# A change to a kernel

A Trainium2 kernel in raw Bass. Each change is traced through the code before it is run; then its result is given, and at the end why.

## The inputs

From the reference program:

~~~python
D_MODEL = 2048
BATCH = 1
SEQ = 256
DEPTH = 2
HEAD_DIM = 128
DIL_CONFIGS = ((128, 1), (512, 4), (2048, 16))
N_GROUPS_A = len(DIL_CONFIGS)
HEADS_PER_GROUP_A = 8
WIDTH_A = HEADS_PER_GROUP_A * HEAD_DIM
N_HEADS_B = D_MODEL // HEAD_DIM
WIDTH_B = N_HEADS_B * HEAD_DIM
ROT_DIM = HEAD_DIM // 4
ROPE_THETA = 500000.0
D_FF = ((8 * D_MODEL + 3 * 256 - 1) // (3 * 256)) * 256
BLOCK = 128
N_A_LAYERS = DEPTH // 2
N_B_LAYERS = DEPTH - N_A_LAYERS
EPS = 1e-6
NEG_INF = -1e30
kernel_name = 'yoco_dilated_fox_hybrid'
_drawn_inputs = setup_inputs
def setup_inputs(seed: int = 0) -> dict:
    key = jax.random.key(seed)
    ks = jax.random.split(key, 24)
    def nrm(k, shape, scale):
        return jax.random.normal(k, shape, jnp.float32) * scale
    def gain(k, shape):
        return 1.0 + 0.02 * jax.random.normal(k, shape, jnp.float32)
    d = D_MODEL
    return {
        'x': nrm(ks[0], (BATCH, SEQ, d), 1.0),
        'c': nrm(ks[1], (BATCH, d), 1.0),
        'w_ada': nrm(ks[2], (DEPTH, d, 6 * d), 0.5 * d ** -0.5),
        'b_ada': nrm(ks[3], (DEPTH, 6 * d), 0.02),
        'g_norm_attn': gain(ks[4], (DEPTH, d)),
        'g_norm_ffn': gain(ks[5], (DEPTH, d)),
        'w_qkv_a': nrm(ks[6], (N_A_LAYERS, d, 3 * N_GROUPS_A * WIDTH_A), d ** -0.5),
        'g_qk_a': gain(ks[7], (N_A_LAYERS, 2, N_GROUPS_A, HEAD_DIM)),
        'w_o_a': nrm(ks[8], (N_A_LAYERS, WIDTH_A, d), WIDTH_A ** -0.5),
        'w_ada_kv': nrm(ks[9], (d, 2 * d), 0.5 * d ** -0.5),
        'b_ada_kv': nrm(ks[10], (2 * d,), 0.02),
        'g_norm_kv': gain(ks[11], (d,)),
        'w_kv': nrm(ks[12], (d, 2 * WIDTH_B), d ** -0.5),
        'g_k_b': gain(ks[13], (HEAD_DIM,)),
        'w_f': nrm(ks[14], (d, N_HEADS_B), 0.5 * d ** -0.5),
        'b_f': jax.random.uniform(ks[15], (N_HEADS_B,), jnp.float32, 1.0, 5.0),
        'w_q_b': nrm(ks[16], (N_B_LAYERS, d, WIDTH_B), d ** -0.5),
        'g_q_b': gain(ks[17], (N_B_LAYERS, HEAD_DIM)),
        'w_o_b': nrm(ks[18], (N_B_LAYERS, WIDTH_B, d), WIDTH_B ** -0.5),
        'w_ffn_in': nrm(ks[19], (DEPTH, d, 2 * D_FF), d ** -0.5),
        'w_ffn_out': nrm(ks[20], (DEPTH, D_FF, d), D_FF ** -0.5),
    }
def setup_inputs(seed=0):
    import zlib
    import numpy as np
    out = dict(_drawn_inputs(seed))
    spreads = {}
    factors = {'g_norm_attn': 8.0,
     'g_norm_ffn': 6.483,
     'g_qk_a': 8.0,
     'b_ada_kv': 8.0,
     'g_norm_kv': 8.0,
     'g_k_b': 8.0,
     'w_f': 6.469,
     'g_q_b': 8.0}
    for name, (base, spread) in spreads.items():
        noise = np.random.default_rng([zlib.crc32(name.encode()), seed]).standard_normal(out[name].shape)
        drawn = base * np.exp(spread * noise) if base else spread * noise
        out[name] = jnp.asarray(drawn.astype(out[name].dtype))
    for name, factor in factors.items():
        out[name] = (out[name] * factor).astype(out[name].dtype)
    return out
~~~

## The kernel

This version passes the check below. Parts that the changes do not touch are left out, as marked.

~~~python
from contextlib import ExitStack, contextmanager
import concourse.bass as bass
from concourse import mybir
P = 128
SEQ, D = 256, 2048
RT = SEQ // P
KT = D // P
CW = 512
GK = 2
RAW = 8
SPLIT = 4
ADA = 4
# ... lines 13 to 20 left out
FJ = D_FF // CW
FFN_OUT_KT = CW // P
NC = D // CW
CG = KT // GK
ADA_BLOCKS_LAYER = 6 * D // ADA_W
HALF = CG // 2
# ... lines 27 to 35 left out
    def step(self, k=1):
        self.n += k
        return self.value()
# ... lines 39 to 49 left out
def build(nc, x, c, w_ada, b_ada, g_norm_attn, g_norm_ffn, w_qkv_a, g_qk_a, w_o_a, w_ada_kv, b_ada_kv, g_norm_kv,
# ... lines 51 to 55 left out
    with ExitStack() as ctx:
        def sb(name, shape, dt=f32):
            return ctx.enter_context(nc.sbuf_tensor(name, shape, dt))
        def sem(name):
            return ctx.enter_context(nc.semaphore(name))
        raw = sb("raw", [P, RAW, GK, CW])
        w_hi = sb("w_hi", [P, SPLIT, GK, CW], f32r)
        w_lo = sb("w_lo", [P, SPLIT, GK, CW], f32r)
        h_hi = sb("h_hi", [P, KT, SEQ], f32r)
        h_lo = sb("h_lo", [P, KT, SEQ], f32r)
        m_hi = sb("m_hi", [P, FFN_OUT_KT, SEQ], f32r)
        m_lo = sb("m_lo", [P, FFN_OUT_KT, SEQ], f32r)
        ada = sb("ada", [P, ADA, ADA_W])
        acc = sb("acc", [P, ADA_W])
        arena = sb("arena", [P, 72 * 256])
        ident = sb("ident", [P, P])
        tri_ones = sb("tri_ones", [P, 2 * P])
        caus = sb("caus", [P, 2 * P])
        cols = sb("cols", [P, 322])
        mods = sb("mods", [P, 14 * KT])
        c_act = sb("c_act", [P, KT])
        block_sum = sb("block_sum", [P, ADA_W // P])
# ... lines 78 to 83 stand in the diff
        ss8 = sb("ss8", [P, 8])
        ms8 = sb("ms8", [P, 8])
        rms8 = sb("rms8", [P, 8])
        rstd8 = sb("rstd8", [P, 8])
        top = sb("top", [P, S_RING, HEAD_BATCH])
        neg_top = sb("neg_top", [P, S_RING, HEAD_BATCH])
        total = sb("total", [P, S_RING, HEAD_BATCH])
        inv_total = sb("inv_total", [P, S_RING, HEAD_BATCH])
        wf_raw = sb("wf_raw", [P, KT, HEADS_B])
        wf_hi = sb("wf_hi", [P, KT, HEADS_B], f32r)
        wf_lo = sb("wf_lo", [P, KT, HEADS_B], f32r)
        bf_rows = sb("bf_rows", [P, HEADS_B])
        gq_scaled = sb("gq_scaled", [P, 1])
        def area(kb, *shape):
            n = 1
            for s in shape:
                n *= s
            flat = arena[:, kb * 256:kb * 256 + n]
            if len(shape) == 1:
                return flat
            names = "abcd"[:len(shape)]
            return flat.rearrange(f"p ({' '.join(names)}) -> p {' '.join(names)}", **dict(zip(names, shape)))
        xs = area(0, RT, D)
        ys = area(16, RT, D)
        yacc = area(16, RT, D)
        vecs = area(52, 3, P)
        qT = area(0, GROUPS * 4, SEQ)
        kT = area(12, GROUPS * 4, SEQ)
        va = area(24, RT, GROUPS, CW)
        oa = area(36, RT, D // 2)
        tq = area(44, 8, P)
        sq = area(48, 8, P)
        s_a = [area(52 + 3 * k, GROUPS, SEQ) for k in range(S_RING)]
        msk_a = area(64, RT * GROUPS * SEQ)
        tq_first = area(56, 8, P)
        pe_tiles = area(64, 2, ADA_W)
        ropes = area(70, 2, P)
        turn4 = area(52, 4, P)
        gate = area(48, D)
        silu = area(56, RT, CW)
        mid = area(60, RT, CW)
        diag = area(60, 2, CW)
        full = [area(64, 4, SEQ), area(68, 4, SEQ)]
        full0 = [area(36, 4, SEQ), area(40, 4, SEQ)]
        qo = area(0, HEADS_B, SEQ)
        fb = area(16, 2, HEAD_BATCH, 3, P)
        s_b = [area(at, HEAD_BATCH, SEQ) for at in (28, 64, 68)]
        bc = acc[:, :].rearrange("p (a h j n) -> p a h j n", a=2, h=2, j=2)
        kTb = area(32, HEADS_B, SEQ)
        vb = area(48, RT, D)
        tqb = area(64, 8, P)
        sqb = area(68, 8, P)
        gqk = sb("gqk", [P, 2, GROUPS * P])
        n_f = RT * HEADS_B
        lf0, lf1, lf2, lf3, z_neg, neg_logf, fq = (
            gqk[:, 0, k * n_f:(k + 1) * n_f].rearrange("p (r h) -> p r h", r=RT) for k in range(7))
        lf = (lf0, lf1, lf2, lf3)
        A, B, C, E = [ctx.enter_context(nc.psum_tensor(f"pair{n}", [P, RT, CW], f32)) for n in "ABCE"]
        PAIR = (A, B, C, E)
        pA, pB, pC, pE = range(4)
# ... lines 144 to 153 left out
        hi_done = sem("hi_done")
        split_done = sem("split_done")
        mm_done = sem("mm_done")
        ada_done = sem("ada_done")
        ada_pe_full = [sem(f"ada_pe_full{k}") for k in range(2)]
        ada_pe_done = sem("ada_pe_done")
        col_done = sem("col_done")
        emptied = [sem(f"emptied{n}") for n in "ABCE"]
        turned = sem("turned")
# ... lines 163 to 168 stand in the diff
        y_done = sem("y_done")
        y_act_done = sem("y_act_done")
        part_act = sem("part_act")
        part_dve = sem("part_dve")
        gain_done = sem("gain_done")
        squared = sem("squared")
        inv8 = sem("inv8")
        root8 = sem("root8")
        roped = sem("roped")
# ... lines 178 to 181 left out
        diag_done = sem("diag_done")
        ones_done = sem("ones_done")
# ... lines 184 to 198 left out
        plan = {}
# ... lines 200 to 212 left out
        def _(pe):
            pe.sem_inc(mm_done, SPLIT)
            pe.sem_inc(col_done, 1)
            uses = [Tally() for _ in PAIR]
# ... lines 217 to 219 left out
            exp_t, y_t, roped_t, diag_t, bc_t = (Tally() for _ in range(5))
            def use(p):
                if uses[p].n:
                    pe.wait_ge(emptied[p], uses[p].value())
                uses[p].step()
            def granule(n, left_hi, left_lo, kt0, pair, first, last):
                pe.wait_ge(split_done, split_t.step())
                for t in range(GK):
                    for r in range(RT):
                        hi = left_hi[:, kt0 + t, r * P:(r + 1) * P]
                        lo = left_lo[:, kt0 + t, r * P:(r + 1) * P]
                        a, z = first and t == 0, last and t == GK - 1
                        nc.tensor.matmul(pair[:, r, :], hi, w_hi[:, n % SPLIT, t, :], start=a, stop=False)
                        nc.tensor.matmul(pair[:, r, :], hi, w_lo[:, n % SPLIT, t, :], start=False, stop=False)
                        mm = nc.tensor.matmul(pair[:, r, :], lo, w_hi[:, n % SPLIT, t, :], start=False, stop=z)
                mm.then_inc(mm_done, 1)
            def chunk(p, n0, norm=None, granules=CG):
                use(p)
                for k in range(granules):
                    if norm is not None and k % 2 == 0:
                        pe.wait_ge(lhs_lo, norm + k // 2 + 1)
                    granule(n0 + k, h_hi, h_lo, k * GK, PAIR[p], k == 0, k == granules - 1)
            def mod_block(p):
                pe.wait_ge(ada_done, ada_t.step(KT))
                use(p)
                for q in range(ADA_W // P):
                    mm = nc.tensor.matmul(wide(PAIR[p])[:, q * P:(q + 1) * P], acc[:, q * P:(q + 1) * P], ident[:, :],
                                          start=True, stop=True, is_transpose=True)
                mm.then_inc(col_done, 1)
            def mod_tile():
# ... lines 250 to 252 left out
                if kt == PE_TILE - 1:
                    use(pE)
# ... lines 255 to 263 left out
            def mod_first_block():
                pe.wait_ge(ada_done, ada_t.step(KT - KT // PE_TILE))
                n = ADA_W // P
                for q in range(n):
                    at = KT // PE_TILE * n + q
                    mm = nc.tensor.matmul(E[:, 0, at:at + 1], acc[:, q * P:(q + 1) * P], tri_ones[:, P:P + 1],
                                          start=True, stop=True)
                mm.then_inc(col_done, 1)
            def turn(p, tiles):
                use(p)
                for k, tile in enumerate(tiles):
                    mm = nc.tensor.matmul(wide(PAIR[p])[:, k * P:(k + 1) * P], tile, ident[:, :], start=True, stop=True,
                                          is_transpose=True)
                mm.then_inc(turned, 1)
            def turn_quarter(e, p, into):
                if e != 3:
                    pe.wait_ge(y_done, y_t.step())
                    pe.wait_ge(y_act_done, y_t.value())
                turn(into, [ys[:, r, kt * P:(kt + 1) * P] for kt in range(4 * p, 4 * p + 4) for r in range(RT)])
            def turn_norm(e):
# ... lines 284 to 297 stand in the diff
                    if n <= last:
                        use(n % 2)
                        scores(n, *steps[n]).then_inc(qk_done, 1)
                        if between is not None:
                            between(n)
                    if 1 <= n <= last + 1:
                        pe.wait_ge(exp_done, exp_t.step())
                        use(pC)
                        probs(n - 1, *steps[n - 1]).then_inc(p_turned, 1)
                    if n >= 2:
                        if n == last + 2:
                            pe.wait_ge(emptied[pC], uses[pC].value())
                        use(pE)
                        outs(n - 2, *steps[n - 2]).then_inc(pv_done, 1)
            pe.wait_ge(vecs_in, 16 * 11)
            use(pC)
            for k, n in enumerate((P, P, 66)):
                mm = nc.tensor.matmul(C[:, 0, k * P:k * P + n], vecs[0:n, k, :], ident[0:n, 0:n], start=True, stop=True,
# ... lines 316 to 321 left out
            for p, into in enumerate((pA, pB, pE)):
                turn_quarter(0, p, into)
            plan["first"] = [u.n for u in uses]
            q_tiles, k_tiles = ([t[:, r * 4 + h, :] for h in range(4) for r in range(RT)] for t in (tq, tq_first))
            for part in range(2):
                for n in range(3 * HALF):
                    p, k = n // HALF, n % HALF
                    if part == 0 and k == 0:
                        use(p)
                    if k % 2 == 0:
                        pe.wait_ge(lhs_lo, 2 * part + k // 2 + 1)
                    granule(3 * HALF * part + n, h_hi, h_lo, (HALF * part + k) * GK, PAIR[p], part == 0 and k == 0,
                            part == 1 and k == HALF - 1)
                    if part == 0:
# ... lines 336 to 341 left out
                    if part == 1 and n == 2 * HALF:
                        pe.wait_ge(roped, roped_t.step())
                        turn(pE, q_tiles)
                if part == 0:
# ... lines 346 to 348 left out
            mod_block(pB)
            for half in range(2):
                plan["qkv", half] = [u.n for u in uses]
                with repeat(pe, GROUPS - (half == 0), (split_t, 3 * CG), (ada_t, KT), (roped_t, 2), (uses[pA], 1), (uses[pB], 2),
                            (uses[pC], 1), (uses[pE], 2)):
                    chunk(pA, 0, norm=0)
                    chunk(pB, CG)
                    pe.wait_ge(roped, roped_t.step())
                    turn(pE, [tq[:, r * 4 + h, :] for h in range(4) for r in range(RT)])
                    chunk(pC, 2 * CG)
                    pe.wait_ge(roped, roped_t.step())
                    turn(pE, [tq[:, r * 4 + h, :] for h in range(4) for r in range(RT)])
                    mod_block(pB)
                def scores(n, h, qt):
                    for g in range(GROUPS):
                        mm = nc.tensor.matmul(wide(PAIR[n % 2])[:, g * SEQ:g * SEQ + keys(qt)],
# ... lines 365 to 367 left out
                def probs(n, h, qt):
                    for g in range(GROUPS):
                        for kt in range(qt + 1):
                            at = g * SEQ + kt * P
                            mm = nc.tensor.matmul(wide(C)[:, at:at + P], s_a[n % S_RING][:, g, kt * P:(kt + 1) * P],
                                                  ident[:, :], start=True, stop=True, is_transpose=True)
# ... lines 374 to 376 left out
                        for kt in range(qt + 1):
                            mm = nc.tensor.matmul(E[:, 0, 0:P], s_a[n % S_RING][:, g, kt * P:(kt + 1) * P],
                                                  va[:, kt, g, h * P:(h + 1) * P], start=g == 0 and kt == 0,
                                                  stop=g == GROUPS - 1 and kt == qt)
                    return mm
                plan["attn", half] = [u.n for u in uses]
                pe.wait_ge(emptied[pC], uses[pC].value())
                pe.wait_ge(emptied[pE], uses[pE].value())
                attention([(h, qt) for h in range(4) for qt in range(RT)], scores, probs, outs)
            pe.wait_ge(emptied[pE], uses[pE].value())
# ... lines 387 to 393 stand in the diff
                chunk(q % 2, q * (CG // 2), granules=CG // 2)
            mod_block(pC)
            def out_chunk(p, n0):
                use(p)
                for k in range(2):
                    granule(n0 + k, m_hi, m_lo, k * GK, PAIR[p], k == 0, k == 1)
            def ffn(e, passes, mod_first):
                def hidden():
                    pe.wait_ge(emptied[pB], uses[pB].value())
                    turn(pE, [mid[:, r, k * P:(k + 1) * P] for k in range(4) for r in range(RT)])
                chunk(pA, 0, norm=4 * e)
                chunk(pB, CG)
                if mod_first:
                    mod_block(pC)
                for times, with_mod in passes:
                    tallies = [(split_t, 3 * CG), (uses[pA], 2), (uses[pB], 1), (uses[pC], 2)]
                    tallies += [(ada_t, KT), (uses[pE], 3)] if with_mod else [(uses[pE], 2)]
                    with repeat(pe, times, *tallies):
                        chunk(pA, 0)
                        hidden()
                        chunk(pB, CG)
                        pe.wait_ge(emptied[pE], uses[pE].value())
                        for k, p in enumerate((pC, pE, pA, pC)):
                            out_chunk(p, 2 * CG + 2 * k)
# ... lines 418 to 427 stand in the diff
            with repeat(pe, 2, (split_t, 4 * CG), (ada_t, KT), (uses[pA], 2), (uses[pB], 2), (uses[pC], 1),
                        (uses[pE], 2)):
                for c2 in range(2):
                    chunk(pA, 2 * c2 * CG, norm=8)
                    chunk(pB, (2 * c2 + 1) * CG)
                    pe.wait_ge(emptied[pA], uses[pA].value())
                    turn(pE, [tqb[:, r * 4 + h, :] for h in range(4) for r in range(RT)])
                mod_block(pC)
            pe.wait_ge(wf_done, 1)
            plan["z"] = [u.n for u in uses]
            use(pC)
# ... lines 439 to 445 left out
            for q in range(4):
                chunk(q % 2, q * CG, norm=12)
                if q:
                    pe.wait_ge(emptied[1 - q % 2], uses[1 - q % 2].value())
                    turn(pE, [tqb[:, r * 4 + h, :] for h in range(4) for r in range(RT)])
                if q == 0:
                    pe.wait_ge(lf_dve, 2)
                    use(pC)
                    nc.tensor.matmul(C[:, 0, 0:HEADS_B], tri_ones[:, 0:P], neg_logf[:, 0, :], start=True, stop=True)
                    nc.tensor.matmul(C[:, 1, 0:HEADS_B], tri_ones[:, P:2 * P], neg_logf[:, 0, :], start=True, stop=False)
                    nc.tensor.matmul(C[:, 1, 0:HEADS_B], tri_ones[:, 0:P], neg_logf[:, 1, :], start=False,
                                     stop=True).then_inc(z_done, 1)
                if q == 2:
                    mod_block(pC)
            def forget_keys(i, into):
# ... lines 461 to 463 left out
                for h in range(2):
                    at = into[:, h * SEQ:(h + 1) * SEQ]
                    nc.tensor.matmul(at[:, 0:P], bc[:, i % 2, h, 0, :], tri_ones[:, 0:P], start=True, stop=True)
                    nc.tensor.matmul(at[:, P:2 * P], bc[:, i % 2, h, 0, :], tri_ones[:, P:2 * P], start=True,
                                     stop=False)
                    mm = nc.tensor.matmul(at[:, P:2 * P], bc[:, i % 2, h, 1, :], tri_ones[:, 0:P], start=False,
                                          stop=True)
                mm.then_inc(fk_done, 1)
            plan["fk"] = uses[pC].n
            use(pC)
            for i in range(2):
                forget_keys(i, C[:, i, :])
            pe.wait_ge(emptied[pB], uses[pB].value())
            turn(pE, [tqb[:, r * 4 + h, :] for h in range(4) for r in range(RT)])
            pe.wait_ge(emptied[pE], uses[pE].value())
            def scores(n, hg, qt):
                for h in range(HEAD_BATCH):
                    head = hg * HEAD_BATCH + h
                    mm = nc.tensor.matmul(wide(PAIR[n % 2])[:, h * SEQ:h * SEQ + keys(qt)],
# ... lines 483 to 485 left out
            def probs(n, hg, qt):
                for h in range(HEAD_BATCH):
                    for kt in range(qt + 1):
                        at = h * SEQ + kt * P
                        mm = nc.tensor.matmul(wide(C)[:, at:at + P], s_b[n % S_RING][:, h, kt * P:(kt + 1) * P],
                                              ident[:, :], start=True, stop=True, is_transpose=True)
# ... lines 492 to 495 left out
                    for kt in range(qt + 1):
                        mm = nc.tensor.matmul(E[:, 0, h * P:(h + 1) * P], s_b[n % S_RING][:, h, kt * P:(kt + 1) * P],
                                              vb[:, kt, head * P:(head + 1) * P], start=kt == 0, stop=kt == qt)
                return mm
            def between(n):
                if n < 6:
                    forget_keys(n + 2, E[:, 1, :])
            plan["attn_b"] = [u.n for u in uses]
            attention([(hg, qt) for hg in range(4) for qt in range(RT)], scores, probs, outs, between)
# ... lines 505 to 511 stand in the diff
                chunk(q % 2, q * CG)
                if q == 2:
                    mod_block(pC)
            turn_norm(4)
            ffn(4, [(2, True), (FJ - 3, False)], False)
        @block.sync
        def _(sp):
            used = Tally()
            m = Tally()
# ... lines 521 to 557 left out
            sp.dma_start(ident[:, :], causal[:, 2 * P:3 * P]).then_inc(vecs_in, 16)
            sp.dma_start(tri_ones[:, :], causal[:, 3 * P:5 * P]).then_inc(vecs_in, 16)
# ... lines 560 to 564 left out
            def load_first_group(n):
                part, q, k = n // (3 * HALF), n // HALF % 3, n % HALF
                at = q * (GROUPS * HEADS_A * P)
                load(n, rows(w_qkv_a[0], HALF * part + k)[:, :, at:at + CW])
# ... lines 569 to 577 left out
            for n in range(3 * HALF, 3 * HALF + SPLIT):
# ... lines 579 to 584 left out
            for n in range(2 * HALF):
                load_first_group(3 * HALF + SPLIT + n)
# ... lines 587 to 593 left out
            for half in range(2):
                done = 1 - half
                with repeat(sp, GROUPS - done, (used, 3 * CG), (m, KT)) as g:
                    for n in range(3 * CG):
                        at = (g + done) * (HEADS_A * P) + (n // CG * GROUPS * HEADS_A * P + half * CW)
                        load(n, rows(w_qkv_a[0], n % CG)[:, :, ds(at, CW)])
                        if n >= CG:
                            load_ada(ada_src(w_mod[0], n - CG, g + (done + 4 + GROUPS * half)))
            for n in range(2 * CG):
# ... lines 603 to 606 left out
                load(n, rows(w_o_a[0], k)[:, :, n // (CG // 2) * CW:(n // (CG // 2) + 1) * CW])
                if n >= CG:
                    load_ada(ada_src(w_mod[0], n - CG, 10))
            def ffn(layer, passes, tiles, pass_tiles=()):
                wi, wo = w_ffn_in[layer], w_ffn_out[layer]
                for n in range(2 * CG):
                    load(n, rows(wi, n % CG)[:, :, n // CG * D_FF:n // CG * D_FF + CW])
# ... lines 614 to 616 left out
                for times, which, first in passes:
                    with repeat(sp, times, (used, 3 * CG), *([(m, KT + (len(pass_tiles) if done == 0 else 0))] if which is not None else [])) as i:
                        for n in range(3 * CG):
                            if n < 2 * CG:
                                at = i * CW + (n // CG * D_FF + (done + 1) * CW)
                                load(n, rows(wi, n % CG)[:, :, ds(at, CW)])
                            else:
                                q, k = (n - 2 * CG) // 2, n % 2
                                hidden = wo.rearrange("(j k t p) n -> k p t j n", p=P, t=GK, k=2)[k]
                                src = hidden[:, :, ds(i + done, 1), q * CW:(q + 1) * CW]
# ... lines 627 to 632 left out
                for n in range(CG):
                    q, k = n // 2, n % 2
                    at = (FJ - 1) * CW + k * GK * P
                    load(n, wo[at:at + GK * P, q * CW:(q + 1) * CW].rearrange("(t p) n -> p t n", p=P))
            ffn(0, [(1, 1, 0), (3, 1, 1), (6, 2, 0)],
                [(kt, 10) for kt in range(CG, KT)] + [(kt, 11) for kt in range(CG)], [(kt, 11) for kt in range(CG, KT)])
            with repeat(sp, 2, (used, 4 * CG), (m, KT)) as i:
                for n in range(4 * CG):
                    q = n // CG
                    load(n, rows(w_kv, n % CG)[:, :, ds(i * (2 * CW) + (q // 2 * CW + q % 2 * D), CW)])
# ... lines 643 to 646 left out
            for n in range(4 * CG):
                load(n, rows(w_q_b[0], n % CG)[:, :, n // CG * CW:(n // CG + 1) * CW])
                if CG <= n < CG + KT:
                    load_ada(ada_src(w_mod[2], n - CG, 8))
            for n in range(4 * CG):
# ... lines 652 to 655 left out
                load(n, rows(w_o_b[0], n % CG)[:, :, n // CG * CW:(n // CG + 1) * CW])
# ... lines 657 to 659 left out
            for q in range(NC):
                sp.wait_ge(x_done, 12 + q + 1)
                sp.dma_start(by_tile(out[0])[:, :, q * CW:(q + 1) * CW], xs[:, :, q * CW:(q + 1) * CW]
# ... lines 663 to 665 left out
        def _(act):
            w_t = Tally()
            turned_t, p_t, top_t, lo_t, root_t, gain_t, inv8_t, ones_t = (Tally() for _ in range(8))
            def split(k):
                act.wait_ge(raw_full[k % RAW], landed(w_t, RAW))
                act.wait_ge(mm_done, w_t.value(1))
                nc.scalar.activation(w_hi[:, k % SPLIT], raw[:, k % RAW], ACT.Copy).then_inc(hi_done, 1)
                w_t.step()
            def round_lhs(p, into):
                act.wait_ge(turned, turned_t.step())
                nc.scalar.activation(into, wide(PAIR[p]), ACT.Copy).then_inc(lhs_hi, 1)
            def square_sums(e, q):
                if e == 0:
                    act.wait_ge(x_in, 16)
                else:
                    act.wait_ge(x_done, {1: 0, 2: 4, 4: 8}[e] + q + 1)
                at = slice(q * CW, (q + 1) * CW)
                for r in range(RT):
                    ins = nc.scalar.activation(ys[:, r, at], xs[:, r, at], ACT.Square, accum_out=ss_parts[:, r, q:q + 1])
# ... lines 685 to 690 stand in the diff
                act.wait_ge(root, root_t.value())
            def normalize(q):
                at = slice(q * CW, (q + 1) * CW)
                nc.scalar.activation(ys[:, 1, at], xs[:, 1, at], ACT.Copy, scale=rstd[:, 1:2]).then_inc(y_act_done, 1)
            def norm(e, full):
                shift, _, _ = NORMS[e]
                if e != 3:
                    root_rows(e)
                    for q in range(2):
                        normalize(q)
                act.wait_ge(gain_done, gain_t.step())
                for p in range(4):
                    act.wait_ge(turned, turned_t.step())
                    if p % 2 == 0:
                        if p:
                            act.wait_ge(lhs_lo, lo_t.value(1))
                        for k in range(4):
                            kt = 4 * p + k
                            ins = nc.scalar.activation(full[p % 2][:, k, :], wide(PAIR[p])[:, k * SEQ:(k + 1) * SEQ],
# ... lines 710 to 712 left out
                        act.wait_ge(emptied[p], plan["norm", e][p] + 1)
                    else:
                        act.wait_ge(emptied[p], plan["norm", e][p] + 1)
# ... lines 716 to 720 left out
            def keep_gate():
                pairs = plan["gate", ones_t.n // 4][0]
                for k in range(4):
                    p = pairs[k // 2]
                    act.wait_ge(ones_done, ones_t.step())
                    ins = nc.scalar.activation(gate[:, k * CW:(k + 1) * CW], PAIR[p][:, k % 2, :], ACT.Copy)
                    ins.then_inc(gate_done if k % 2 == 0 else emptied[p], 1)
            def attention(n_steps, s_tiles, n_parts, n_tops):
                def turn_back(n):
                    act.wait_ge(p_turned, p_t.step())
                    turned_p = wide(C)[:, 0:n_parts * SEQ].rearrange("p (g k) -> p g k", g=n_parts)
                    nc.scalar.activation(s_tiles[n % S_RING][:, :, 0:keys(n % 2)], turned_p[:, :, 0:keys(n % 2)],
                                         ACT.Copy).then_inc(emptied[pC], 1)
# ... lines 734 to 744 left out
            def square(p, into):
                act.wait_ge(mm_done, w_t.value())
                nc.scalar.activation(into, PAIR[p][:, :, :], ACT.Square).then_inc(squared, 1)
            def root_heads():
                act.wait_ge(inv8, inv8_t.step())
                nc.scalar.activation(rstd8[:, :], rms8[:, :], ACT.Sqrt).then_inc(root8, 1)
            act.wait_ge(emptied[pC], 1)
# ... lines 752 to 768 left out
            modulate_quarter(0, lambda k: wide(A)[:, k * SEQ:(k + 1) * SEQ], full0[0]).then_inc(emptied[pA], 1)
            act.wait_ge(emptied[pA], 1)
            round_quarter(0)
            turned_t.step()
            act.wait_ge(emptied[pB], 1)
            round_quarter(1)
            for p in (2, 3):
# ... lines 776 to 779 left out
                if p == 2:
                    for k in range(SPLIT):
                        split(k)
            lo_t.step(4)
            for k in range(SPLIT, 3 * HALF + 2):
                split(k)
# ... lines 786 to 792 left out
            for k in range(3 * HALF + 2, 3 * HALF + SPLIT):
                split(k)
            for k in range(3 * HALF, 6 * HALF):
                split(SPLIT + k)
                if k == 4 * HALF - 1:
                    square(pA, sq)
                if k == 5 * HALF - 1:
                    square(pB, sq)
# ... lines 801 to 807 left out
            nc.scalar.activation(va[:, :, 0, :], C[:, :, :], ACT.Copy).then_inc(emptied[pC], 1)
            nc.scalar.activation(kT[:, 0:4, :].rearrange("p a b -> p (a b)"), wide(E), ACT.Copy
                                 ).then_inc(emptied[pE], 1)
            for half in range(2):
                done = 1 - half
                with repeat(act, GROUPS - done, (w_t, 3 * CG), (turned_t, 2), (inv8_t, 2)) as g:
                    for k in range(3 * CG):
                        split(SPLIT + k)
                        if k == 7:
                            square(pA, sq)
                        if k == 8:
                            root_heads()
                        if k == 15:
                            square(pB, sq)
# ... lines 822 to 829 left out
                    nc.scalar.activation(va[:, :, ds(g + done, 1), :].rearrange("p r g n -> p r (g n)"), C[:, :, :], ACT.Copy
                                         ).then_inc(emptied[pC], 1)
# ... lines 832 to 840 left out
            for k in range(2 * CG):
                split(SPLIT + k)
                if k % 4 == 1 and k > 4:
                    square_sums(1, k // 4 - 1)
            def ffn():
                def part(n, turned_before):
                    for k in range(n):
                        split(SPLIT + k)
                        if k == CG - 1 and turned_before:
                            round_lhs(pE, m_hi[:, :, :])
                        if k == CG:
                            act.wait_ge(mm_done, w_t.value())
                            nc.scalar.activation(silu, A[:, :, :], ACT.Silu).then_inc(emptied[pA], 1)
                part(2 * CG, False)
                with repeat(act, FJ - 1, (w_t, 3 * CG), (turned_t, 1)):
                    part(3 * CG, True)
# ... lines 857 to 860 left out
            for k in range(CG):
                split(SPLIT + k)
# ... lines 863 to 865 left out
            with repeat(act, 2, (w_t, 4 * CG), (turned_t, 2), (inv8_t, 2)) as i:
                for k in range(4 * CG):
                    split(SPLIT + k)
                    if k % (2 * CG) == 7:
                        square(pA, sqb)
                    if k % (2 * CG) == 8:
                        root_heads()
                    if k % (2 * CG) == 2 * CG - 1:
# ... lines 874 to 876 left out
                        nc.scalar.activation(vb[:, :, ds(i * (2 * CW) + q * CW, CW)], B[:, :, :], ACT.Copy
                                             ).then_inc(emptied[pB], 1)
# ... lines 879 to 893 left out
            for q in range(4):
                for k in range(CG):
                    split(SPLIT + k)
# ... lines 897 to 905 left out
            for k in range(4 * CG):
                split(SPLIT + k)
# ... lines 908 to 911 left out
            for k in range(CG - SPLIT):
                split(SPLIT + k)
        @block.vector
        def _(dve):
# ... lines 916 to 925 left out
            def split(k):
                dve.wait_ge(hi_done, lo_t.value(1))
                nc.vector.tensor_tensor(w_lo[:, k % SPLIT], raw[:, k % RAW], w_hi[:, k % SPLIT].bitcast(f32),
                                        ALU.subtract).then_inc(split_done, 1)
                lo_t.step()
            def modulate(first=None):
                slot, kt = m_t.n % ADA, m_t.n % KT
                done = (m_t.n + 4 * KT // PE_TILE) // KT + 1
                if first is not None:
                    kt, done = first[0], first[1] + 1
                dve.wait_ge(ada_full[slot], landed(m_t, ADA))
                if kt == 0:
                    dve.wait_ge(col_done, done if m_t.i is None else m_t.i * (m_t.per // KT) + done)
                    ins = nc.vector.tensor_scalar(acc[:, :], ada[:, slot], c_act[:, 0:1], None, ALU.mult)
                else:
                    dve.wait_ge(ada_done, m_t.value(ADA))
                    ins = nc.vector.scalar_tensor_tensor(out=acc[:, :], in0=ada[:, slot], scalar=c_act[:, kt:kt + 1],
                                                         in1=acc[:, :], op0=ALU.mult, op1=ALU.add)
                ins.then_inc(ada_done, 1)
                m_t.step()
            def modulate_first(t):
                if t % PE_TILE != PE_TILE - 1:
                    modulate((t % KT, t // KT))
            def keep_block(p, place=None):
# ... lines 950 to 952 left out
                if place is None:
                    parts = wide(PAIR[p]).rearrange("p (a b) -> p a b", b=P)
                else:
                    parts = PAIR[p][:, 0, 0:(KT // PE_TILE + 1) * n].rearrange("p (a b) -> p b a", b=n)
# ... lines 957 to 960 left out
            def norm_stats():
# ... lines 962 to 966 left out
                for q in range(NC):
                    at = slice(q * CW, (q + 1) * CW)
# ... lines 969 to 980 left out
            def norm_split(e, full):
                shift, _, _ = NORMS[e]
                def modulated(p):
                    dve.wait_ge(turned, turned_t.value(p + 1))
                    for k in range(4):
                        kt = 4 * p + k
                        ins = nc.vector.tensor_scalar(full[1][:, k, :], wide(PAIR[p])[:, k * SEQ:(k + 1) * SEQ],
# ... lines 988 to 1001 left out
            def lo_of(p, hi, lo):
                dve.wait_ge(lhs_hi, lhs_hi_t.step())
                nc.vector.tensor_tensor(lo, wide(PAIR[p]), hi.bitcast(f32), ALU.subtract).then_inc(emptied[p], 1)
# ... lines 1005 to 1009 left out
            def head_scale(p, into):
                dve.wait_ge(root8, root8_t.step())
                dve.wait_ge(turned, turned_t.value())
                nc.vector.tensor_tensor(into, wide(PAIR[p]).rearrange("p (h d) -> p h d", d=P),
                                        rstd8[:, :].unsqueeze(2).to_broadcast([P, 8, P]), ALU.mult
                                        ).then_inc(emptied[p], 1)
            def diagonal(v, k):
                if k >= 2:
                    dve.wait_ge(ones_done, ones_t.value(k - 1))
                nc.vector.tensor_tensor(diag[:, k % 2].rearrange("p (a b) -> p a b", b=P),
                                        ident[:, :].unsqueeze(1).to_broadcast([P, 4, P]),
                                        vector(v)[:, 4 * k:4 * k + 4].unsqueeze(2).to_broadcast([P, 4, P]), ALU.mult
                                        ).then_inc(diag_done, 1)
            def gate_ready(n):
                pairs, before = plan["gate", n]
                dve.wait_ge(emptied[pairs[1]], before[pairs[1]] + 1)
            def add_gated(p, at, ahead):
                dve.wait_ge(mm_done, lo_t.value(ahead))
                dve.wait_ge(split_done, lo_t.value(RAW))
                for r in range(RT):
                    ins = nc.vector.tensor_tensor(silu[:, r, :], PAIR[p][:, r, :], gate[:, ds(at, CW)], ALU.mult)
                chained(ins)
                for r in range(RT):
                    nc.vector.tensor_tensor(xs[:, r, ds(at, CW)], xs[:, r, ds(at, CW)], silu[:, r, :], ALU.add
                                            ).then_inc(x_done if r else emptied[p], 1)
            def attention(steps, s_tiles, bias, n_parts, n_tops, key, o_rows, between=None):
                before, per = plan[key], n_parts // n_tops
                for n in range(len(steps) + 2):
                    if n < len(steps):
                        o, seen = n % S_RING, keys(steps[n][1])
                        dve.wait_ge(qk_done, qk_t.step())
                        for j in range(n_tops):
                            scores = wide(PAIR[n % 2])[:, j * per * SEQ:(j + 1) * per * SEQ]
# ... lines 1043 to 1063 left out
            nc.vector.tensor_copy(cols[:, :], C[:, 0, 0:322]).then_inc(emptied[pC], 1)
            dve.wait_ge(emptied[pC], 1)
# ... lines 1066 to 1084 left out
            modulate_quarter(1, lambda k: wide(B)[:, k * SEQ:(k + 1) * SEQ], full0[1]).then_inc(emptied[pB], 1)
# ... lines 1086 to 1088 left out
            for k in range(SPLIT // 2):
                split(k)
            for n, tiles in enumerate(TILES_FIRST):
                if SPLIT // 2 + n < 3 * HALF:
                    split(SPLIT // 2 + n)
# ... lines 1094 to 1102 left out
            for p in (2, 3):
                split(3 * HALF + p - 2)
                lo_quarter(p, full0)
            for k in range(3 * HALF + 2, 3 * HALF + SPLIT):
                split(k)
            for n in range(3 * HALF):
                k = 3 * HALF + n
                split(SPLIT + k)
                if k in (4 * HALF - 1, 5 * HALF - 1):
                    head_stats(sq)
                if k in (4 * HALF, 5 * HALF):
                    first = k == 4 * HALF
                    head_scale(pA if first else pB, tq if first else tq_first)
                for _ in range(TILES_SECOND[n]):
                    modulate()
            turned_t.step(2)
            keep_block(pB)
            for half in range(2):
                with repeat(dve, GROUPS - (half == 0), (lo_t, 3 * CG), (m_t, KT), (blk_t, 1), (own_t, 5), (turned_t, 2),
                            (sq_t, 2), (root8_t, 2)):
                    for k in range(3 * CG):
                        split(SPLIT + k)
                        if k < KT:
                            modulate()
                        if k in (7, 16):
                            head_stats(sq)
                        if k == 9:
                            head_scale(pA, tq)
                            turned_t.step()
                        if k == 18:
                            head_scale(pB, tq)
                            turned_t.step()
                    keep_block(pB)
# ... lines 1136 to 1146 left out
            for p in range(2):
                lo_of(p, h_hi[:, 4 * p:4 * p + 4, :].rearrange("p a b -> p (a b)"),
                      h_lo[:, 4 * p:4 * p + 4, :].rearrange("p a b -> p (a b)"))
            turned_t.step(2)
            diagonal(GATES[0], 2)
            diagonal(GATES[0], 3)
            ones_t.step(4)
            gate_ready(0)
            dve.wait_ge(x_in, 32)
# ... lines 1156 to 1166 stand in the diff
                def turned_lo():
                    lo_of(pE, m_hi[:, :, :].rearrange("p a b -> p (a b)"), m_lo[:, :, :].rearrange("p a b -> p (a b)"))
                    turned_t.step()
                def part(n, with_mod, outputs):
                    for k in range(n):
                        split(SPLIT + k)
                        if with_mod and k < KT:
                            modulate()
                        if k == CG and outputs:
                            turned_lo()
                        if k == 2 * CG - 1:
                            dve.wait_ge(emptied[pA], a_t.value(1))
                            chained(nc.vector.tensor_tensor(mid[:, 0, :], silu[:, 0, :], B[:, 0, :], ALU.mult))
                            nc.vector.tensor_tensor(mid[:, 1, :], silu[:, 1, :], B[:, 1, :], ALU.mult
                                                    ).then_inc(emptied[pB], 1)
                        if k >= 2 * CG and k % 2:
                            q = (k - 2 * CG) // 2
                            p = (pC, pE, pA, pC)[q]
                            at = yacc[:, :, q * CW:(q + 1) * CW]
                            nc.vector.tensor_tensor(at, PAIR[p][:, :, :], at, ALU.add).then_inc(emptied[p], 1)
                    a_t.step(2 if outputs else 1)
                a_t = Tally(plan["norm", e][pA] + 1)
                part(2 * CG, mod_first, False)
                if mod_first:
                    keep_block(pC)
                dve.wait_ge(zeroed, layer + 1)
                for times, with_mod in passes:
                    tallies = [(lo_t, 3 * CG), (own_t, 2 if with_mod else 1), (lhs_hi_t, 1), (turned_t, 1), (a_t, 2)]
                    tallies += [(m_t, KT), (blk_t, 1)] if with_mod else []
                    with repeat(dve, times, *tallies):
# ... lines 1197 to 1210 stand in the diff
                        p = (pC, pE, pA, pC)[q]
                        if q == 0:
                            gate_ready(2 * layer + 1)
                        dve.wait_ge(mm_done, SPLIT + n0 + k + 1)
                        at = slice(q * CW, (q + 1) * CW)
                        if q:
                            dve.wait_ge(x_done, 8 * layer + 4 + q)
                        chained(nc.vector.tensor_tensor(yacc[:, :, at], PAIR[p][:, :, :], yacc[:, :, at], ALU.add))
                        for r in range(RT):
                            ins = nc.vector.tensor_tensor(silu[:, r, :], yacc[:, r, at], gate[:, at], ALU.mult)
                        chained(ins)
                        for r in range(RT):
# ... lines 1223 to 1229 stand in the diff
            norm_split(1, full)
# ... lines 1231 to 1236 stand in the diff
                for k in range(4 * CG):
                    split(SPLIT + k)
                    if k % CG < 4:
                        modulate()
                    if k % (2 * CG) == 7:
                        head_stats(sqb)
                    if k % (2 * CG) == 9:
                        head_scale(pA, tqb)
                        turned_t.step()
                keep_block(pC)
# ... lines 1247 to 1249 left out
            ins.then_inc(emptied[pC], 1)
            dve.wait_ge(emptied[pC], plan["z"][pC] + 1)
# ... lines 1252 to 1257 left out
            for q in range(4):
                for k in range(CG):
                    split(SPLIT + k)
                    if q * CG + k < KT:
                        modulate()
# ... lines 1263 to 1265 left out
                if q == 0:
                    dve.wait_ge(z_done, 2)
                    nc.vector.tensor_scalar(fq[:, :, :], C[:, :, 0:HEADS_B], -1.0, None, ALU.mult
                                            ).then_inc(emptied[pC], 1)
                if q == 2:
                    keep_block(pC)
            def forget_bias(i, keys_at):
# ... lines 1273 to 1282 left out
                ins.then_inc(emptied[pC] if i == 1 else fk_read, 1)
                if i == 1:
                    dve.wait_ge(emptied[pC], plan["fk"] + 1)
# ... lines 1286 to 1309 left out
            for k in range(4 * CG):
                last = k == 4 * CG - 1
                if last:
                    add_gated(k // CG % 2, k // CG * CW, 1)
                split(SPLIT + k)
                if k < KT:
                    modulate()
                if k % CG == CG - 1 and not last:
                    add_gated(k // CG % 2, k // CG * CW, 0)
                if k == 3 * CG:
                    keep_block(pC)
# ... lines 1321 to 1325 left out
        def _(pool):
            own_p = Tally()
            def gain_and_rotate(pair, uses_t, which, g, rows):
# ... lines 1329 to 1334 left out
                def part(k):
# ... lines 1336 to 1341 left out
                chained(nc.gpsimd.tensor_tensor(part(0), half(0), cos, ALU.mult),
                        nc.gpsimd.tensor_tensor(part(1), half(1), sin, ALU.mult),
                        nc.gpsimd.tensor_tensor(part(2), half(1), cos, ALU.mult),
                        nc.gpsimd.tensor_tensor(part(3), half(0), sin, ALU.mult))
                chained(nc.gpsimd.tensor_tensor(half(0), part(0), part(1), ALU.subtract))
                nc.gpsimd.tensor_tensor(half(1), part(2), part(3), ALU.add).then_inc(roped, 1)
            gain_and_rotate(pA, plan["first"][pA] + 1, 0, 0, tq)
            gain_and_rotate(pB, plan["first"][pB] + 1, 1, 0, tq_first)
            for half in range(2):
                before, done = plan["qkv", half], 1 - half
                with repeat(pool, GROUPS - done, (own_p, 12)) as g:
                    gain_and_rotate(pA, g + (before[pA] + 1), 0, g + done, tq)
                    gain_and_rotate(pB, g * 2 + (before[pB] + 1), 1, g + done, tq)
# ... lines 1355 to 1358 left out
            for i in range(HEADS_B // 2):
                if i >= 2:
                    pool.wait_ge(fk_done, i - 1)
                for h in range(2):
                    for j in range(RT):
                        ins = nc.gpsimd.tensor_scalar(bc[:, i % 2, h, j, :], tri_ones[:, P:2 * P],
# ... lines 1365 to 1402 left out
~~~

## The check

Each version is built for the chip and then run in the instruction-level simulator with its race detector on. The run must end, and the outputs must be finite and agree with the reference within bounds. A version can fail by a data race, a semaphore race, a deadlock, NaN or inf, wrong values, a read of memory that it has not written, or a refusal by the build. The simulator fills memory that was never written with NaN and refuses most reads of bytes that still belong to an earlier tile. The race detector takes semaphore waits and drains, with what follows from them, as order. Queue order serves between TensorE's matmuls and transposes, except in the row-tile case below; on another engine it does not order a compute instruction's write after an earlier compute instruction's read, whatever the distance. It also counts as data races, when nothing orders them, two engines on one PSUM bank and 32-partition quadrant, reads included; two matmuls from different row tiles of one tiling mode into one bank and quadrant; and two Pool instructions in which different Q7 cores both read or both write the same 16 partitions, the cores being counted from each operand's start partition. A wait on an engine's compute instruction covers its earlier compute instructions. Most reads of SBUF or PSUM bytes last written under another tensor's name are refused, padding included.

## Change 1, to the kernel above

~~~diff
--- before.py
+++ after.py
@@ -78,6 +78,7 @@
         gain = sb("gain", [P, KT])
         ss_parts = sb("ss_parts", [P, RT, NC])
         ss = sb("ss", [P, RT])
+        warm = sb("warm", [P, 1])
         ms = sb("ms", [P, RT])
         rms = sb("rms", [P, RT])
         rstd = sb("rstd", [P, RT])
@@ -163,6 +164,7 @@
         lhs_hi = sem("lhs_hi")
         lhs_lo = sem("lhs_lo")
         c_done = sem("c_done")
+        warmed = sem("warmed")
         sumsq = sem("sumsq")
         rms_inv = sem("rms_inv")
         root = sem("root")
@@ -284,14 +286,15 @@
                 plan["norm", e] = [u.n for u in uses]
                 for p in range(4):
                     turn_quarter(e, p, p)
-            def gate_rows(pairs):
-                plan["gate", diag_t.n // 4] = pairs, [u.n for u in uses]
-                for p in pairs:
-                    use(p)
-                    for k in range(2):
-                        pe.wait_ge(diag_done, diag_t.step())
-                        nc.tensor.matmul(PAIR[p][:, k, :], tri_ones[:, P:2 * P], diag[:, k, :], start=True,
-                                         stop=True).then_inc(ones_done, 1)
+            def gate_row(pairs, part):
+                if part == 0:
+                    plan["gate", diag_t.n // 4] = pairs, [u.n for u in uses]
+                p = pairs[part]
+                use(p)
+                for k in range(2):
+                    pe.wait_ge(diag_done, diag_t.step())
+                    nc.tensor.matmul(PAIR[p][:, k, :], tri_ones[:, P:2 * P], diag[:, k, :], start=True,
+                                     stop=True).then_inc(ones_done, 1)
             def attention(steps, scores, probs, outs, between=None):
                 last = len(steps) - 1
                 for n in range(len(steps) + 2):
@@ -387,7 +390,8 @@
             pe.wait_ge(consts_in, 16 * 4)
             for p in range(2):
                 turn(p, [oa[:, r, kt * P:(kt + 1) * P] for kt in range(4 * p, 4 * p + 4) for r in range(RT)])
-            gate_rows((pC, pE))
+            for part in range(2):
+                gate_row((pC, pE), part)
             for p in range(2):
                 pe.wait_ge(emptied[p], uses[p].value())
             for q in range(NC):
@@ -418,10 +422,12 @@
                         if with_mod:
                             mod_block(pE)
                 hidden()
-                gate_rows((pA, pB))
+                gate_row((pA, pB), 0)
                 pe.wait_ge(emptied[pE], uses[pE].value())
                 for k, p in enumerate((pC, pE, pA, pC)):
                     out_chunk(p, 2 * k)
+                    if k == 0:
+                        gate_row((pA, pB), 1)
             turn_norm(1)
             ffn(1, [(FJ - 1, True)], True)
             turn_norm(2)
@@ -505,7 +511,8 @@
             pe.wait_ge(emptied[pE], uses[pE].value())
             for p in range(4):
                 turn(p, [qo[:, kt, r * P:(r + 1) * P] for kt in range(4 * p, 4 * p + 4) for r in range(RT)])
-            gate_rows((pC, pE))
+            for part in range(2):
+                gate_row((pC, pE), part)
             for p in range(2):
                 pe.wait_ge(emptied[p], uses[p].value())
             for q in range(NC):
@@ -685,6 +692,7 @@
                 if q == NC - 1:
                     ins.then_inc(sumsq, 1)
             def root_rows(e):
+                nc.scalar.activation(warm[:, :], ident[:, 0:1], ACT.Sqrt).then_inc(warmed, 1)
                 square_sums(e, NC - 1)
                 act.wait_ge(rms_inv, root_t.step())
                 nc.scalar.activation(rstd[:, :], rms[:, :], ACT.Sqrt).then_inc(root, 1)
@@ -1156,11 +1164,12 @@
             for k in range(2 * CG):
                 last = k == 2 * CG - 1
                 if last:
-                    modulate()
                     add_gated(k // 4 % 2, k // 4 * CW, 1)
                 split(SPLIT + k)
                 if not last:
                     modulate()
+                    if k == 1:
+                        modulate()
                     if k % 4 == 3:
                         add_gated(k // 4 % 2, k // 4 * CW, 0)
             def ffn(e, layer, passes, mod_first):
@@ -1197,14 +1206,15 @@
                         part(3 * CG, with_mod, True)
                         if with_mod:
                             keep_block(pE)
-                turned_lo()
                 for k in range(4):
+                    if k == 2:
+                        turned_lo()
                     diagonal(GATES[2 * layer + 1], k)
                 ones_t.step(4)
                 last = layer == 1
                 n0 = lo_t.n - SPLIT
                 for k in range(CG):
-                    if k < SPLIT or not last and k < CG - 1:
+                    if k < SPLIT:
                         split(SPLIT + k)
                     if k % 2:
                         q = k // 2
@@ -1223,7 +1233,7 @@
                             nc.vector.tensor_tensor(xs[:, r, at], xs[:, r, at], silu[:, r, :], ALU.add
                                                     ).then_inc(x_done if r else emptied[p], 1)
                 if not last:
-                    split(SPLIT + CG - 1)
+                    split(CG)
             norm_gain(1)
             norm_stats()
             keep_block(pC)
@@ -1231,6 +1241,8 @@
             ffn(1, 0, [(FJ - 1, True)], True)
             norm_gain(2)
             norm_stats()
+            for k in range(1, SPLIT):
+                split(k)
             norm_split(2, full)
             with repeat(dve, 2, (lo_t, 4 * CG), (m_t, KT), (blk_t, 1), (own_t, 5), (turned_t, 2), (sq_t, 2),
                         (root8_t, 2)):
~~~

### Trace

1. The diff in order.
 - `warm` [P,1] and semaphore `warmed` are new.
 - PE: `gate_rows(pairs)` becomes `gate_row(pairs, part)`, with the plan recorded at part 0. The two attention call sites loop over both parts.
 - PE `ffn` tail: part 0 (pA) stays after `hidden()`; part 1 (pB) moves behind the first `out_chunk` (pC).
 - ACT `root_rows`: a Sqrt from `ident[:, 0:1]` into `warm`.
 - DVE output projection: one `modulate()` moves from the last trip to k == 1.
 - DVE `ffn` tail: `turned_lo()` moves from before `diagonal` 0 to between `diagonal` 1 and 2. It touches `m_hi`, `m_lo`, pE.
 - DVE `ffn` splits: for layer 0, four in the loop and one after, with three more before `norm_split(2)`.

2. `warm`. The source `ident` is filled by a DMA on `vecs_in`. ACT begins with `act.wait_ge(emptied[pC], 1)`, posted by the DVE copy of C to `cols`, which consumes PE transposes issued after `pe.wait_ge(vecs_in, 16 * 11)` that read `ident`. So the bytes are there before the first warm-up, provided its call follows that wait, as the order of the printed ACT code has it. Does a second write of `warm` race with the first? Each `root_rows` ends with `act.wait_ge(root, root_t.value())` on a later ACT instruction, and that covers the earlier write. `warm` has no reader and `warmed` no waiter. The operand is a [P,1] fp32 SBUF tile, legal for ScalarE. Closed.

3. `gate_row` bookkeeping. `plan["gate", diag_t.n // 4]` is taken at part 0, with `diag_t.n` a multiple of 4. In the `ffn` tail, between part 0 and part 1, only pE's wait and `out_chunk(pC, 0)` run, so `uses[pB].n` is unchanged and `before[pairs[1]] + 1` still names the right fill of pB. At the attention sites both parts run back to back, the old sequence exactly. Closed.

4. Can PE and DVE deadlock in the `ffn` tail? PE: `hidden()` turn into pE, then diag 1 and 2, then `emptied[pE]`, then `out_chunk(pC)`, then diag 3 and 4. DVE: diagonal 0, diagonal 1, `turned_lo()` (posts `emptied[pE]`), diagonal 2 after ones_done 1, diagonal 3 after ones_done 2, then the splits. The first `out_chunk` needs granules 0 and 1, and SPLIT = 4 are already split ahead. ACT's `keep_gate` needs four ones_done counts, and PE posts the last two after that chunk. No cycle appears in the printed lines.

5. The `ffn` splits. CG = KT/GK = 8. Layer 0 formerly made 7 + 1 = 8 calls: arguments 4..10, then 11. Now: 4..7 in the loop, 8 after it, then 1, 2, 3 before `norm_split(2)`; total 8. Slots: 8 % 4 = 0 and 8 % 8 = 0; argument 1 stands where 9 stood, and 9 % 8 = 1, 9 % 4 = 1; 2 and 3 match 10 and 11 likewise. ACT still splits eight granules. The eight granules of the four out chunks are covered: four ahead plus four in the loop. Later granules belong to the next phase. For layer 1, `k < SPLIT` is what the old condition gave when `last` held. Closed.

6. The output projection. 2*CG = 16 trips. Before: 15 trips with one `modulate()` plus one in the last, 16 = KT. Now: 15 plus the extra at k = 1, also 16. At k = 1 the second call needs ada tile 2, loaded by SP after raw load n = 10. That raw load needs the slot of granule 2 free, which was split long before (DVE has split argument 5 by then). At k = 14 it needs tile 15, issued after raw load 23, whose slot held granule 15; DVE has split argument 18. The ada ring is recycled on earlier `modulate` calls. Count and feed hold.

7. The moved `turned_lo()`: what waits went with it? It calls `lo_of(pE, ...)`, which begins `dve.wait_ge(lhs_hi, lhs_hi_t.step())`. ACT posts `lhs_hi` in `round_lhs` after `act.wait_ge(turned, ...)`, and PE posts `turned` on the last transpose of `turn`. So that wait told DVE that PE's transposes in `hidden()` were complete. Those transposes read `mid[:, r, k * P:(k + 1) * P]`.

8. Do the diagonals touch those bytes? `mid = area(60, RT, CW)` covers elements 60*256 = 15360 to 15360 + 2*512 = 16384 of `arena`. `diag = area(60, 2, CW)` covers 15360 to 16384. The same 4 KiB per partition. `diagonal(.., 0)` writes `diag[:, 0]`, which is `mid[:, 0, :]`; `diagonal(.., 1)` writes `diag[:, 1]`, which is `mid[:, 1, :]`.

9. Is any other order left between PE's read of `mid` and the first two diagonals? `diagonal` waits only `if k >= 2`. In the last pass DVE writes `mid` at k == 2*CG - 1 (15), posting `emptied[pB]`; trips 16 to 23 then handle the four out chunks, with adds to `yacc`. Their waits reach the out-chunk matmuls, and PE issues the final `hidden()` only after those chunks (and, for layer 1's counterpart with mod, after `mod_block(pE)`, which `keep_block(pE)` consumes). So every wait DVE has made refers to PE work ahead of the transposes. `hidden()` itself does `use(pE)`, which waits for `emptied[pE]`, an increment DVE makes before it reaches `diagonal`. PE can therefore still be reading, or not have begun, when DVE writes. A left-out line in the pass loop could not help, since the transposes come after the loop on PE.

10. In the other direction, PE waits on `diag_done` only after the transposes are issued, so nothing makes them follow the diagonal. The engines run independently: the Trainium skill's architecture page says they synchronize only through semaphores and that unsynced access to the same memory is a hazard. The pair is a PE read of `arena` against a DVE write of the same bytes, at the first `ffn` call (e = 1, layer 0, last pass without mod). It recurs at e = 4.

11. Weighing: `warm`, the plan, splits, `modulate` and the PE reorder hold. The removed order in step 9 is certain on every schedule, for the two accesses are unordered whatever the timing. It may also spoil values in `m_hi`, since a diagonal of gates would be transposed in place of the hidden tile, but the detector meets the unordered pair first. The forecast is a data race on the `mid`/`diag` bytes.

Verdict before the run: it fails with a data race (chance of passing: 4 in 100).

### Result

The version failed with a data race.

~~~text
RaceCondition: Single-core race (core 0)
READ(arena) without proper synchronization with prior op WRITE(arena) which is DVE instruction #1067, but this READ is only synchronized with DVE instructions through #1066.
Prior Instruction I-12187 : DVE TensorTensor out=[dt.float32@arena_set+15360:[[18432, 128], [1, 512]]] in=[dt.float32@ident_set:[[128, 128], [0, 4], [1, 128]], dt.float32@mods_set+80:[[224, 128], [1, 4], [0, 128]]] op=AluOpType.mult  update:S[diag_done]++1
Current Instruction I-2697 :  PE Matmult wait:S[emptiedE]>=66 out=[dt.float32@pairE_set:[[1024, 128], [1, 128]]] in=[dt.float32@ident_set:[[128, 128], [1, 128]], dt.float32@arena_set+15360:[[18432, 128], [1, 128]]] start_tensor_calc=True stop_tensor_calc=True is_transpose=True tile_size=(128, 128) tile_position=(0, 0) 
~~~

## Trying a fix

Steps 7 to 9 found it. I-2697 is the PE transpose in `hidden()` reading `mid` at `arena` element 15360; DVE #1067 (I-12187) is `diagonal` 0 writing `diag` there. Its `emptiedE` >= 66 wait orders it only behind DVE #1066. DVE needs a `turned` wait first.

~~~diff
--- before.py
+++ after.py
@@ -1207,4 +1207,5 @@
                         if with_mod:
                             keep_block(pE)
+                dve.wait_ge(turned, turned_t.value(1))
                 for k in range(4):
                     if k == 2:
~~~

`turned` is posted by the last transpose of `hidden()`, so waiting for `turned_t.value(1)` puts both early diagonals behind every read of `mid`, in both `ffn` calls. PE needs no `diag_done` before that post, so no cycle forms, and `turned_lo()` keeps its place and its step. The risks are a `turned_t` count that left-out lines leave inexact, likely exact since `norm_split` relies on it, and a second fault in the moved splits or gate rows. Chance of passing: 88 in 100.

The patched version passed the check.

The run confirms that the `turned` wait closes the race in both `ffn` calls, and that the `turned_t` count, which the forecast leaned on left-out lines for, is sound; the patched version was not run on a chip. The patch cures the fault. It gives up the overlap of the first two diagonals with the transposes; giving `diag` bytes outside `mid` would be the other place to mend.

## Why change 1 failed

The rule is the one the Trainium skill's architecture page gives: engines synchronize only through semaphores, and unsynced access to the same memory is a hazard. The kernel before the change had the same overlap of `mid` and `diag`; the `lhs_hi` wait inside `turned_lo()` protected it. A chip is exposed too, since gate diagonals could replace hidden values before PE reads them; how often is not run.

The trace in hindsight. The forecast was right, by the real cause. Step 10 is false in "e = 1, layer 0, last pass without mod": that call is `ffn(1, 0, [(FJ - 1, True)], True)`, so its passes carry mod. Step 9 is false in "layer 1's counterpart with mod": e = 4 ends with `(FJ - 3, False)`. The two were swapped, without effect on the finding. Steps 2 and 6 lean on left-out lines (ACT's order, the later ada loads); the patched version keeps those edits, as it does the reordered PE gate rows and the splits, so the check accepts them together.

To carry over. When a call that contains a wait is moved later past other accesses, list the reads and writes of the other engines that the wait covered, and compare their byte ranges with those of the accesses it now follows, aliased buffers included. A pair that shares bytes, with a write among the two, needs another order.
